# A change to a kernel

A Trainium2 kernel in raw Bass. Each change is traced through the code before it is run; then its result is given, and at the end why.

## The inputs

From the reference program:

~~~python
D_MODEL = 1024
BATCH = 1
SEQ = 256
DEPTH = 2
DEC_BATCH = 1
DEC_SEQ = 256
PAST_LEN = 128
GRID_W = 64
Q_BLOCK = 128
ROPE_THETA = 10000.0
EPS = 1e-6
N_HEADS_A = 8
N_KV_HEADS_A = 2
HEAD_DIM_A = 64
N_HEADS_B = 8
QK_NOPE_DIM = 64
QK_ROPE_DIM = 32
V_DIM_B = 64
Q_LORA = 256
KV_LORA = 128
WIDTH_A = N_HEADS_A * HEAD_DIM_A
WIDTH_B = N_HEADS_B * V_DIM_B
D_MIX = WIDTH_A + WIDTH_B
KV_WIDTH_A = N_KV_HEADS_A * HEAD_DIM_A
D_IN = WIDTH_A + 2 * KV_WIDTH_A + Q_LORA + KV_LORA + QK_ROPE_DIM
D_FF = 2816
CONV_W = 3
N_MOD = 6
kernel_name = "hybrid_gqa_mla_convffn_encoder"
_drawn_inputs = setup_inputs
def setup_inputs(seed: int = 0) -> dict:
    key = jax.random.key(seed)
    ks = jax.random.split(key, 24)
    f32 = jnp.float32
    def nrm(k, shape, scale):
        return jax.random.normal(k, shape, f32) * scale
    def gain(k, shape):
        return 1.0 + 0.02 * jax.random.normal(k, shape, f32)
    return {
        "x_prompt": nrm(ks[0], (BATCH, SEQ, D_MODEL), 1.0),
        "x_sample": nrm(ks[1], (DEC_BATCH, DEC_SEQ, D_MODEL), 1.0),
        "c_prompt": nrm(ks[2], (BATCH, D_MODEL), 1.0),
        "c_sample": nrm(ks[3], (DEC_BATCH, D_MODEL), 1.0),
        "w_ada": nrm(ks[4], (DEPTH, D_MODEL, N_MOD * D_MODEL), 0.02),
        "b_ada": nrm(ks[5], (DEPTH, N_MOD * D_MODEL), 0.01),
        "g_attn": gain(ks[6], (DEPTH, D_MODEL)),
        "w_in": nrm(ks[7], (DEPTH, D_MODEL, D_IN), D_MODEL ** -0.5),
        "g_q_a": gain(ks[8], (DEPTH, HEAD_DIM_A)),
        "g_k_a": gain(ks[9], (DEPTH, HEAD_DIM_A)),
        "g_cq": gain(ks[10], (DEPTH, Q_LORA)),
        "w_uq": nrm(ks[11], (DEPTH, Q_LORA, N_HEADS_B * (QK_NOPE_DIM + QK_ROPE_DIM)), Q_LORA ** -0.5),
        "g_ckv": gain(ks[12], (DEPTH, KV_LORA)),
        "w_ukv": nrm(ks[13], (DEPTH, KV_LORA, N_HEADS_B * (QK_NOPE_DIM + V_DIM_B)), KV_LORA ** -0.5),
        "g_out_a": gain(ks[14], (DEPTH, WIDTH_A)),
        "g_out_b": gain(ks[15], (DEPTH, WIDTH_B)),
        "w_o": nrm(ks[16], (DEPTH, D_MIX, D_MODEL), D_MIX ** -0.5),
        "g_ffn": gain(ks[17], (DEPTH, D_MODEL)),
        "w_up": nrm(ks[18], (DEPTH, D_MODEL, 2 * D_FF), D_MODEL ** -0.5),
        "conv_w": nrm(ks[19], (DEPTH, CONV_W, 2 * D_FF), CONV_W ** -0.5),
        "conv_b": nrm(ks[20], (DEPTH, 2 * D_FF), 0.01),
        "w_down": nrm(ks[21], (DEPTH, D_FF, D_MODEL), D_FF ** -0.5),
        "g_final": gain(ks[22], (D_MODEL,)),
    }
def setup_inputs(seed=0):
    import zlib
    import numpy as np
    out = dict(_drawn_inputs(seed))
    spreads = {}
    factors = {'g_attn': 8.0,
     'g_q_a': 8.0,
     'g_k_a': 8.0,
     'g_cq': 8.0,
     'g_ckv': 6.842,
     'g_out_a': 7.082,
     'g_out_b': 7.209,
     'g_ffn': 5.532,
     'conv_b': 8.0,
     'g_final': 2.821}
    for name, (base, spread) in spreads.items():
        noise = np.random.default_rng([zlib.crc32(name.encode()), seed]).standard_normal(out[name].shape)
        drawn = base * np.exp(spread * noise) if base else spread * noise
        out[name] = __import__('jax').numpy.asarray(drawn.astype(out[name].dtype))
    for name, factor in factors.items():
        out[name] = (out[name] * factor).astype(out[name].dtype)
    return out
~~~

## The kernel

This version passes the check below. Parts that the changes do not touch are left out, as marked.

~~~python
from contextlib import ExitStack
import concourse.bass as bass
import numpy as np
from concourse import mybir
F32 = mybir.dt.float32
F32R = mybir.dt.float32r
ALU = mybir.AluOpType
ACT = mybir.ActivationFunctionType
AX_X = mybir.AxisListType.X
P = 128
D_MODEL = 1024
DEPTH = 2
SEQ = 256
NSEQ = 2
T = NSEQ * SEQ
TT = T // P
KD = D_MODEL // P
# ... lines 18 to 21 left out
HD = 64
KV_HEADS = 2
NOPE = 64
ROT = 32
# ... lines 26 to 29 left out
FT = D_FF // P
N_MOD = 6
# ... lines 32 to 41 left out
SLOT = 1024
RING = 4
GROUPS = [8, 8, 6]
# ... lines 45 to 55 left out
SLOTS = _at
assert sum(GROUPS) == FT
PC_GATTN = 0
PC_GFFN = PC_GATTN + KD
PC_GOUT = PC_GFFN + KD
PC_GCQ = PC_GOUT + KD
PC_GCKV = PC_GCQ + 2
PC_BADA = PC_GCKV + 1
PC_CW = PC_BADA + N_MOD * KD
PC_CB = PC_CW + 3 * 2 * FT
NPC = PC_CB + 2 * FT
SHIFT_A, SCALE_A, GATE_A, SHIFT_F, SCALE_F, GATE_F = range(N_MOD)
PAIRS = [("a", s, (p, p + 4)) for s in range(NSEQ) for p in range(4)]
PAIRS += [("b", s, (h, h + 1)) for s in range(NSEQ) for h in range(0, HEADS, 2)]
NP = len(PAIRS)
NA = NP // 2
def pair_tile(j):
    group, _, heads = PAIRS[j]
# ... lines 74 to 79 left out
QK_BLOCKS = [(0, 0, 8), (1, 8, 2)]
# ... lines 81 to 84 left out
ADA_RING = 4
STREAMED = (2, 3)
N_PE = KD * len(STREAMED)
STREAM_ENDS = [4 * a + 3 for a in range(len(STREAMED))]
DVE_SLOTS = [(n, j) for n in range(len(ORDER)) if n not in STREAMED for j in range(KD)]
K_PE = KD + KD // 2
# ... lines 91 to 121 left out
    at = ADA_SLOT_AT[k - ADA_RING]
# ... lines 123 to 162 left out
    return use
HALF_BANKS = (4, 5, 2)
# ... lines 165 to 171 stand in the diff
        def sem(name):
            return ctx.enter_context(nc.semaphore(name))
        def put(name, shape, dt=F32, at=None):
            size = 4 * int(np.prod(shape[1:]))
            if at is None:
                at = base[0]
                base[0] += (size + 31) // 32 * 32
            return nc.alloc_sbuf_tensor_at(name, shape, dt, offset=at)
# ... lines 180 to 183 left out
        at_act = base[0]
# ... lines 185 to 189 left out
        ada_raw = put("ada_raw", [P, 4, SLOT])
        c_all = put("c_all", [P, NSEQ, SLOT])
        ada_prod = put("ada_prod", [P, SLOT])
        at_proj = base[0]
# ... lines 194 to 196 left out
        rstd = put("rstd", [P, TT])
        root = put("root", [P, TT])
        ssum = put("ssum", [P, T])
        mod = put("mod", [P, DEPTH, N_MOD, KD, NSEQ])
        cact = put("cact", [P, KD, NSEQ])
        par = put("par", [P, DEPTH, NPC])
# ... lines 203 to 205 left out
        ident = put("ident", [P, P])
        ones = put("ones", [P, P])
        eps = put("eps", [P, 1])
# ... lines 209 to 211 left out
        st_lat = put("st_lat", [P, 2, 8])
        st_qk = put("st_qk", [P, 2, 40])
        st_o = put("st_o", [P, 2, 8])
        nmx = put("nmx", [P, NP, 4])
        rsum = put("rsum", [P, NP, 4])
# ... lines 217 to 223 stand in the diff
        qn = put("qn", [P, HEADS // 2, T], at=at_h)
        qr = put("qr", [P, HEADS // 2, T], at=at_h + 8192)
# ... lines 226 to 237 left out
        ka_t = put("ka_t", [P, T], at=at_att + 18432)
        ssq_b = put("ssq_b", [P, T], at=at_att + 18432)
# ... lines 240 to 256 stand in the diff
        def stream_sums(a):
# ... lines 258 to 261 left out
        ps = ctx.enter_context(nc.psum_tensor("ps", [P, 8, 512], F32))
        def qk_stat(r, h0, nh):
            return st_qk[:, r, :].rearrange("p (t h) -> p t h", t=TT)[:, :, h0:h0 + nh]
# ... lines 265 to 275 left out
            return cg_sg[:, L, 1]
# ... lines 277 to 289 stand in the diff
        loaded = sem("loaded")
# ... lines 291 to 297 left out
        ada_landed = [sem(f"ada_landed{j}") for j in range(4)]
        ada_used = sem("ada_used")
        ada_streamed = sem("ada_streamed")
        c_padded = sem("c_padded")
# ... lines 302 to 304 left out
        c_ready = sem("c_ready")
        c_rows_ready = sem("c_rows_ready")
# ... lines 307 to 309 left out
        ssum_ready = sem("ssum_ready")
# ... lines 311 to 317 stand in the diff
        sq_q = sem("sq_q")
        lat_sq = sem("lat_sq")
# ... lines 320 to 324 left out
        qk_root = sem("qk_root")
# ... lines 326 to 363 left out
        def wait_full(eng, L, key, plus=0):
            eng.wait_ge(full[bank(key)], n_use(L, key) + 1 + plus)
        def wait_free(eng, L, key, plus=0):
# ... lines 367 to 382 left out
        def _(sp):
# ... lines 384 to 439 stand in the diff
            for n in range(RING, DEPTH * SLOTS):
# ... lines 441 to 445 left out
            for s, k0, k1 in stores:
                c = slice(s * SEQ, (s + 1) * SEQ)
                sp.wait_ge(y_done, KD * s + k1)
                sp.dma_start(y_t[:, k0:k1, c], x[:, k0:k1, c]).then_inc(stored, 16)
            sp.wait_ge(stored, 16 * len(stores))
        @block.gpsimd
        def _(pool):
            nc.gpsimd.memset(ones[:], 1.0)
            nc.gpsimd.memset(eps[:], EPS)
# ... lines 455 to 461 stand in the diff
                c = slice(q * SLOT // 4, (q + 1) * SLOT // 4)
# ... lines 463 to 522 left out
        def _(pe):
            mm = nc.tensor.matmul
            pe.sem_inc(slot_free, RING - 1)
            def slot(L, s):
                pe.wait_ge(split_done, L * SLOTS + s + 1)
# ... lines 528 to 536 left out
            def norm_sums(n, s):
                pe.wait_ge(ssum_ready, 2 * (n - 1) + s + 1)
                for t in range(2):
                    last = mm(ps[:, 6 + s, SEQ + t:SEQ + t + 1], ssum[:, (2 * s + t) * P:(2 * s + t + 1) * P], ones[:, 0:1],
# ... lines 541 to 547 stand in the diff
                last.then_inc(roots_full, 1)
# ... lines 549 to 607 left out
                    last.then_inc(full[bank(key)], 1)
# ... lines 609 to 626 stand in the diff
                for half in range(2):
# ... lines 628 to 650 stand in the diff
                    return product(out, [r[:, k, t * P:t * P + P] for r in (h_hi, h_lo)], w, first, last, release)
                if L == 0:
                    for k in range(KD):
# ... lines 654 to 666 stand in the diff
                            j = slot(L, S_IN + S_CHUNK[0] + k // 2)
# ... lines 668 to 787 left out
                def prob_transposes(j):
                    if j == 0:
                        for p in (1, 2):
                            pe.wait_ge(free[bank(("key", p))], n_use(L, ("key", p)) + 1)
                    pe.wait_ge(pt_ready, NP * L + j)
                    pe.wait_ge(rows_scaled, NP * L + j + 1)
                    for u in range(2):
                        for q in range(2):
                            for k in range(2):
                                last = nc.tensor.transpose(ps[:, PT_BANK + u, k * SEQ + q * P:k * SEQ + q * P + P],
                                                           prob[:, j % 2, 2 * u + q, k * P:k * P + P], ident[:])
                                if j == 0 and u + q + k == 0:
                                    last.then_inc(slot_free, 1)
                    last.then_inc(pt_full, 1)
# ... lines 802 to 832 left out
                def group_spread(n):
                    pe.wait_ge(group_root, 3 * L + n + 1)
                    for t in GROUP_TILES[n]:
                        at = (t - GROUP_TILES[n][0]) * P
                        last = mm(ps[:, SUM_BANK[n], at:at + P], st_o[:, 0, GROUP_AT[n] + t:GROUP_AT[n] + t + 1].broadcast_to([P, P]),
                                  ident[:], start=True, stop=True)
# ... lines 839 to 845 stand in the diff
                    for r in range(2):
                        k = K_PE + 2 * h + r
                        pe.wait_ge(ada_landed[k % 4], 16 * (k // 4 + 1))
# ... lines 849 to 862 left out
                for i in range(NP + 3):
# ... lines 864 to 875 left out
                        expand_keys(3)
# ... lines 877 to 886 stand in the diff
                        group_sums(0)
# ... lines 888 to 953 left out
        def _(act):
            A = nc.scalar.activation
            prepared = [0]
            def prepare(func):
                n = prepared[0]
                prepared[0] += 1
# ... lines 960 to 967 stand in the diff
                c = slice(s * SEQ, (s + 1) * SEQ)
                if k0 == 0:
                    act.wait_ge(mod_ready, max(ADA_NUMBER[(L, sc)], ADA_NUMBER[(L, sh)]) + 1)
                for k in range(k0, k1):
                    act.wait_ge(xn_ready, 16 * n + 8 * s + k + 1)
                    A(h_hi[:, k, c], xn[:, k % 4, c], ACT.Identity, bias=mod[:, L, sh, k, s:s + 1]).then_inc(h_hi_ready, 1)
            def square(n, e):
# ... lines 975 to 981 left out
                A(sq_x[:, e % 2, c], x[:, m, c], ACT.Square).then_inc(sq_ready, 1)
# ... lines 983 to 1009 left out
            def split_hi(L, s):
                n = L * SLOTS + s
                if n < DEPTH * SLOTS:
                    hi_slot(n % RING, n, 16 * (n // RING + 1))
            def group_roots(L, n):
# ... lines 1015 to 1019 left out
                A(st_o[:, 0, at], st_o[:, 1, at], ACT.Exp, scale=-0.5).then_inc(group_root, 1)
            def output_hi(L, e):
                k, c, hi, _ = event(e)
                act.wait_ge(on_ready, N_EVENTS * L + e + 1)
                nc.scalar.copy(hi, o_t[:, k, c]).then_inc(on_hi_ready, 1)
# ... lines 1025 to 1065 stand in the diff
                    split_hi(L, s)
# ... lines 1067 to 1073 stand in the diff
                      scale=par[:, L, PC_GCQ + i:PC_GCQ + i + 1]).then_inc(ct_hi_ready, 1)
                def take_keys_values(b):
                    wait_full(act, L, ("kv", b))
                    kv2 = ps[:, b, :].rearrange("p (t c) -> p t c", t=2)
                    A(sq_k[:, 2 * b:2 * b + 2, :], kv2[:, :, 0:P], ACT.Square).then_inc(qk_sq, 1)
                    nc.scalar.copy(va[:, 2 * b:2 * b + 2, :, 0:HD],
                                   kv2[:, :, P:2 * P].rearrange("p t (g d) -> p t g d", g=2)).then_inc(va_ready, 1)
                for t in range(TT):
                    wait_full(act, L, ("proj", 0, t))
                    A(sq_qk[:, t, :], ps[:, t, :], ACT.Square).then_inc(qk_sq, 1)
# ... lines 1084 to 1088 left out
                for t in range(TT):
                    wait_full(act, L, ("proj", 1, t))
                    A(junk[:, 0:Q_LORA], ps[:, 4 + t, 0:Q_LORA], ACT.Square, scale=Q_LORA ** -0.5,
                      accum_out=st_lat[:, 0, t:t + 1])
                    nc.scalar.drain()
# ... lines 1094 to 1100 stand in the diff
                    latent_hi(i)
                take_keys_values(1)
                def take_nope(p):
                    key = ("uq", p)
                    wait_full(act, L, key)
                    A(qn[:, p, :], ps[:, bank(key), :], ACT.Identity, scale=QK_B ** -0.5).then_inc(free[bank(key)], 1)
# ... lines 1107 to 1113 stand in the diff
                latent_hi(2)
                split_hi(L, S_WO)
# ... lines 1116 to 1139 left out
                for i in range(NP + 2):
# ... lines 1141 to 1146 left out
                    if i < NP:
                        act.wait_ge(max_ready, NP * L + i + 1)
                        for c in range(4):
                            A(prob[:, i % 2, c, :], ps[:, S_BANK[i % 2] + c // 2, (c % 2) * SEQ:(c % 2 + 1) * SEQ],
                              ACT.Exp, bias=nmx[:, i, c:c + 1], accum_out=rsum[:, i, c:c + 1]).then_inc(exp_ready, 1)
                    if L == 0 and 0 <= i - 1 < 4 * len(STREAMED):
# ... lines 1153 to 1155 left out
                        nc.scalar.copy(part_sb(i - 1), ps[:, QT_BANK, 0:SEQ]).then_inc(part_taken, 1)
# ... lines 1157 to 1163 left out
                for e in range(KD // 2, KD):
                    output_hi(L, e)
# ... lines 1166 to 1172 stand in the diff
                    square(2 * L + 1, e)
                norm(2 * L + 1, L, S_WO + KD)
                split_hi(L, S_UP[0] + 4)
                prepare(ACT.Silu)
                for g, n in enumerate(GROUPS):
                    first = sum(GROUPS[:g])
                    with act.Fori(0, n // 2) as it:
                        for e in range(2):
                            tile = L * FT + first + e
                            for half in range(2):
# ... lines 1183 to 1185 left out
                                A(u_sb[:, e, half, :], ps[:, bank(key), :], ACT.Identity,
                                  bias=par[:, L, bass.ds(ft + PC_CB, 1)],
                                  scale=par[:, L, bass.ds(ft + (PC_CW + 2 * FT), 1)]).then_inc(mid_tap, 1)
                            act.wait_ge(taps_done, 2 * it + (tile + 1))
                            A(sil[:, e, :], u_sb[:, e, 1, :], ACT.Silu).then_inc(sil_ready, 1)
                            act.wait_ge(af_ready, 2 * it + (tile + 1))
                            nc.scalar.copy(a_hi[:, bass.ds(2 * it + e, 1), :], af[:, e:e + 1, :]).then_inc(a_hi_ready, 1)
# ... lines 1193 to 1200 left out
                    else:
                        for e in range(N_UPD - 4):
# ... lines 1203 to 1209 stand in the diff
        def _(dve):
            V = nc.vector
            taken = [KD]
            def landed(n, j):
                dve.wait_ge(ada_landed[j % 4], 16 * (stream(n, j) // 4 + 1))
# ... lines 1215 to 1248 left out
            def ada_half_slot(n, q):
# ... lines 1250 to 1254 left out
                for t in range(2):
                    for s in range(NSEQ):
                        V.scalar_tensor_tensor(out=ada_prod[:, 512 * s:512 * s + 512],
                                               in0=ada_raw[:, q % 4, 512 * t:512 * t + 512], scalar=1.0,
                                               in1=ps[:, 6 + s, :], op0=ALU.mult, op1=ALU.mult,
                                               accum_out=part[:, half, 2 * (q % 4) + t, s:s + 1])
                    V.drain()
                dve.sem_inc(ada_used, 1)
# ... lines 1263 to 1266 left out
            def finish(L, v, total):
                m = mod[:, L, v, :, :]
                bias = par[:, L, PC_BADA + v * KD:PC_BADA + (v + 1) * KD]
                V.tensor_tensor(m, total, bias.rearrange("p (k o) -> p k o", o=1).broadcast_to([P, KD, NSEQ]), ALU.add)
                V.drain()
                if v in (SCALE_A, SCALE_F):
# ... lines 1273 to 1275 left out
                    V.tensor_tensor(m, m, par[:, L, g0:g0 + KD].rearrange("p (k o) -> p k o", o=1).broadcast_to(
# ... lines 1277 to 1285 stand in the diff
                if k == 0:
                    dve.wait_ge(roots_full, 2 * n + s + 1)
                V.scalar_tensor_tensor(out=xn[:, k % 4, c], in0=x[:, k, c],
                                       scalar=mod[:, L, (SCALE_A, SCALE_F)[half], k, s:s + 1],
                                       in1=ps[:, 6 + s, 0:SEQ], op0=ALU.mult, op1=ALU.mult).then_inc(xn_ready, 1)
            def residual(n, s, k):
# ... lines 1292 to 1294 left out
                V.scalar_tensor_tensor(out=h_lo[:, k, c], in0=xn[:, k % 4, c],
                                       scalar=mod[:, L, (SHIFT_A, SHIFT_F)[half], k, s:s + 1],
                                       in1=h_hi[:, k, c].bitcast(F32), op0=ALU.add, op1=ALU.subtract).then_inc(h_ready, 1)
# ... lines 1298 to 1303 left out
            def norm(n, key, half_key, gate, between):
# ... lines 1305 to 1324 left out
                    between(e)
# ... lines 1326 to 1332 stand in the diff
                add_square(n, KD + 1)
                first(2, 3)
# ... lines 1335 to 1341 left out
                dve.sem_inc(ssum_ready, 1)
# ... lines 1343 to 1349 stand in the diff
                    final(1, 0, KD)
            def final(s, k0, k1):
                c = slice(s * SEQ, (s + 1) * SEQ)
                if k0 == 0:
                    dve.wait_ge(roots_full, 4 * DEPTH + s + 1)
                    dve.wait_ge(loaded, 16 * N_LOADS)
                for k in range(k0, k1):
                    V.scalar_tensor_tensor(out=x[:, k, c], in0=x[:, k, c], scalar=gfin[:, k:k + 1], in1=ps[:, 6 + s, 0:SEQ],
                                           op0=ALU.mult, op1=ALU.mult).then_inc(y_done, 1)
            def output_scaled(L, e):
                k, c, _, _ = event(e)
                if e % (KD // 2) == 0:
                    dve.wait_ge(group_full, 3 * L + e // (KD // 2) + 1)
                V.scalar_tensor_tensor(out=o_t[:, k, c], in0=o_t[:, k, c], scalar=par[:, L, PC_GOUT + k:PC_GOUT + k + 1],
                                       in1=sum_view(e // (KD // 2)), op0=ALU.mult, op1=ALU.mult).then_inc(on_ready, 1)
# ... lines 1365 to 1385 left out
            def update_x(L, key, k, v, plus=0, done=True):
                wait_full(dve, L, key, plus)
                for s in range(NSEQ):
                    c = slice(s * SEQ, (s + 1) * SEQ)
                    if type(k) is int:
                        xs, gate = x[:, k, c], mod[:, L, v, k, s:s + 1]
                    else:
                        xs, gate = x[:, bass.ds(k, 1), c], mod[:, L, v, bass.ds(k, 1), s]
                    V.scalar_tensor_tensor(out=xs, in0=ps[:, bank(key), c], scalar=gate, in1=xs,
                                           op0=ALU.mult, op1=ALU.add)
                V.drain()
# ... lines 1397 to 1444 stand in the diff
                    V.scalar_tensor_tensor(out=h_lo[:, k, c], in0=xn[:, k % 4, c], scalar=mod[:, 0, SHIFT_A, k, s:s + 1],
                                           in1=h_hi[:, k, c].bitcast(F32), op0=ALU.add,
# ... lines 1447 to 1449 left out
            for L in range(DEPTH):
# ... lines 1451 to 1463 left out
                def rotate(b):
# ... lines 1465 to 1485 left out
                    for t in range(TT):
                        V.tensor_tensor(head_tile(b, t), head_tile(b, t), rope_tmp[:, t, 0:nh * HD], ALU.add)
# ... lines 1488 to 1495 stand in the diff
                                        st_qk[:, 0, :].rearrange("p (t h o) -> p t h o", t=TT, o=1)[:, t, h0:h0 + nh, :]
                                        .broadcast_to([P, nh, HD]), ALU.mult)
# ... lines 1498 to 1502 left out
                for t in range(TT):
# ... lines 1504 to 1511 stand in the diff
                                    ALU.mult)
# ... lines 1513 to 1525 left out
                four = [r[:].rearrange("p t (o d) -> p t o d", o=1).broadcast_to([P, TT, 4, ROT]) for r in (kr_cos, kr_tmp)]
# ... lines 1527 to 1540 left out
                for p in range(HEADS // 2):
                    key = ("uq", HEADS // 2 + p)
                    wait_full(dve, L, key)
                    V.tensor_tensor(halves(qr[:, p, :]), halves(ps[:, bank(key), :]),
                                    tq[:].rearrange("p (o t) -> p o t", o=1).broadcast_to([P, NSEQ, SEQ]), ALU.mult)
                    V.drain()
# ... lines 1547 to 1554 stand in the diff
                    dve.sem_inc(c_padded, 1)
# ... lines 1556 to 1559 left out
                def take_fill(j):
                    dve.wait_ge(qt_full, NA * L + j + 1)
                    if j >= 2:
                        dve.wait_ge(s_full, NP * L + j - 1)
# ... lines 1564 to 1703 left out
def _pack(inp):
    f = {k: np.asarray(v) for k, v in inp.items()}
    xs = np.concatenate([f["x_prompt"].reshape(SEQ, D_MODEL), f["x_sample"].reshape(SEQ, D_MODEL)], 0)
# ... lines 1707 to 1716 stand in the diff
        for q in range(KD):
# ... lines 1718 to 1723 stand in the diff
    ada = np.stack([ada[n, j] for _, n, j in order])
    slots = np.zeros((DEPTH, SLOTS, P, SLOT), np.float32)
# ... lines 1726 to 1737 left out
        at = S_IN + S_CHUNK[c]
# ... lines 1739 to 1752 left out
    first = 0
# ... lines 1754 to 1760 left out
    par = [_columns(f["g_attn"], KD), _columns(f["g_ffn"], KD),
           _columns(f["g_out_a"][:, mix], KD // 2), _columns(f["g_out_b"], KD // 2),
           _columns(f["g_cq"], 2), _columns(f["g_ckv"], 1), _columns(f["b_ada"], N_MOD * KD),
# ... lines 1764 to 1771 stand in the diff
    return {k: np.ascontiguousarray(v) for k, v in ins.items()}
# ... lines 1773 to 1778 left out
    y = nc.dram_tensor("y_t", (P, KD, T), F32, kind="ExternalOutput").ap()
# ... lines 1780 to 1783 left out
~~~

## The check

Each version is built for the chip and then run in the instruction-level simulator with its race detector on. The run must end, and the outputs must be finite and agree with the reference within bounds. A version can fail by a data race, a semaphore race, a deadlock, NaN or inf, wrong values, a read of memory that it has not written, or a refusal by the build. The simulator fills memory that was never written with NaN and refuses most reads of bytes that still belong to an earlier tile. The race detector takes semaphore waits and drains, with what follows from them, as order. Queue order serves between TensorE's matmuls and transposes, except in the row-tile case below; on another engine it does not order a compute instruction's write after an earlier compute instruction's read, whatever the distance. It also counts as data races, when nothing orders them, two engines on one PSUM bank and 32-partition quadrant, reads included; two matmuls from different row tiles of one tiling mode into one bank and quadrant; and two Pool instructions in which different Q7 cores both read or both write the same 16 partitions, the cores being counted from each operand's start partition. A wait on an engine's compute instruction covers its earlier compute instructions. Most reads of SBUF or PSUM bytes last written under another tensor's name are refused, padding included.

## Change 1, to the kernel above

~~~diff
--- before.py
+++ after.py
@@ -165,7 +165,7 @@
 KEY_BANKS = (7, 4, 5, 7)
 USES = [0] * 8
 USE = [plan_banks(L, USES) for L in range(DEPTH)]
-def encoder_kernel(nc, x_t, x_rows, c_t, c_rows, w_slots, shift_slots, ada_slots, params, g_qk, g_fin, tables, q_table, ident_d, y_t):
+def encoder_kernel(nc, x_t, c_t, c_rows, w_slots, first_slots, ada_slots, params, g_qk, g_fin, tables, q_table, ident_d, y_t):
     ctx = ExitStack()
     with ctx:
         base = [16512]
@@ -217,7 +217,7 @@
         rinv = put("rinv", [P, NP, 4])
         va = put("va", [P, TT, KV_HEADS, HD])
         tq = put("tq", [P, SEQ])
-        scale1 = put("scale1", [P, KD])
+        sel_t = put("sel_t", [P, NSEQ])
         part = put("part", [P, 2, KD, NSEQ])
         unread = put("unread", [P, 6 * DEPTH + 1])
         assert base[0] <= nc.sbuf_usable_end, base[0]
@@ -240,17 +240,18 @@
         kr_pad = put("kr_pad", [P, TT, 4, ROT], at=at_att + 20480)
         kr_cos = put("kr_cos", [P, TT, ROT], at=at_att + 22528)
         o_sq = put("o_sq", [P, 2, SEQ], at=at_att + 22528)
-        shift0 = put("shift0", [P, KD, SLOT], at=at_act)
+        first_raw = put("first_raw", [P, KD, SLOT], at=at_act)
         xn = put("xn", [P, 4, T], at=at_o)
         sq_x = put("sq_x", [P, 2, T], at=at_o + 10240)
         junk = put("junk", [P, 512], at=at_o)
-        x_tok = put("x_tok", [P, TT, D_MODEL], at=at_proj)
+        sq0 = put("sq0", [P, KD, T], at=at_proj)
         c_row = put("c_row", [P, D_MODEL], at=at_h)[0:NSEQ, :]
         sq_qk = put("sq_qk", [P, TT, HEADS * HD], at=at_o)
         rope_tmp = put("rope_tmp", [P, TT, HEADS * HD], at=at_o + 8192)
         sq_k = proj[:, :, C_V:C_V + P]
         c_pad = ada_prod[:, 0:KD * 32].rearrange("p (k c) -> p k c", k=KD)
-        sel = scale1[:, 0:NSEQ]
+        sel = sel_t[:]
+        scale_bias = part[:, 1].rearrange("p k s -> p (k s)")[:, 0:KD]
         def part_sb(h):
             at = KD * 32 + h % 3 * SEQ
             return ada_prod[:, at:at + SEQ]
@@ -277,13 +278,18 @@
         cos_b = tab[:, 0, 2 * HD:].rearrange("p (e d) -> p e d", e=2)
         sin_b = tab[:, 1, 2 * HD:].rearrange("p (e d) -> p e d", e=2)
         c_landed = sem("c_landed")
-        shift0_landed = [sem(f"shift0_landed{k}") for k in range(KD)]
-        shift_full = sem("shift_full")
-        shift_done = sem("shift_done")
+        first_landed = [sem(f"first_landed{k}") for k in range(KD)]
+        columns_full = sem("columns_full")
+        columns_taken = sem("columns_taken")
+        vector_full = sem("vector_full")
+        vector_done = sem("vector_done")
+        scale_bias_ready = sem("scale_bias_ready")
         par_first_landed = sem("par_first_landed")
         par_landed = sem("par_landed")
         x_landed = [sem(f"x_landed{q}") for q in range(KD // 2)]
-        rows_landed = [sem(f"rows_landed{t}") for t in range(TT)]
+        sq0_ready = sem("sq0_ready")
+        sq0_summed = sem("sq0_summed")
+        sums0_full = sem("sums0_full")
         row_ready = sem("row_ready")
         rows_full = sem("rows_full")
         ident_landed = sem("ident_landed")
@@ -311,7 +317,6 @@
         sums_full = sem("sums_full")
         roots_full = sem("roots_full")
         rstd_ready = sem("rstd_ready")
-        root_ready = sem("root_ready")
         xn_ready = sem("xn_ready")
         h_hi_ready = sem("h_hi_ready")
         h_ready = sem("h_ready")
@@ -384,56 +389,44 @@
             def load_ada(n_vec, kt):
                 k = KD * n_vec + kt
                 before = k - ADA_RING
-                if K_PE <= before < K_PE + N_PE:
+                if 0 <= before < KD:
+                    sp.wait_ge(columns_full, before + 1)
+                elif K_PE <= before < K_PE + N_PE:
                     sp.wait_ge(ada_streamed, before - K_PE + 1)
-                else:
-                    sp.wait_ge(ada_used, ADA_RING + before + 1 - (N_PE if before >= K_PE else 0))
+                elif before >= 0:
+                    sp.wait_ge(ada_used, before - KD + 1 - (N_PE if before >= K_PE else 0))
                 sp.dma_start(ada_raw[:, kt % 4, :], ada_slots[k]).then_inc(ada_landed[kt % 4], 16)
             def load_slot(n):
                 j = n % RING
                 sp.wait_ge(raw_free, n + 1)
                 sp.dma_start(w_raw[:, j, :], w_slots[n]).then_inc(raw_landed[j], 16)
-            def load_shift(k):
-                sp.dma_start(shift0[:, k, :], shift_slots[k]).then_inc(shift0_landed[k], 16)
+            def load_first(j):
+                sp.dma_start(first_raw[:, j, :], first_slots[j]).then_inc(first_landed[j], 16)
+                load_ada(0, j)
             def load_x(q):
                 sp.dma_start(x[:, 2 * q:2 * q + 2, :], x_t[:, 2 * q:2 * q + 2, :]).then_inc(x_landed[q], 16)
-            def load_rows(t):
-                sp.dma_start(x_tok[:, t, :], x_rows[:, t, :]).then_inc(rows_landed[t], 16)
             sp.dma_start(cact[:], c_t).then_inc(c_landed, 16)
             sp.dma_start(c_row, c_rows).then_inc(c_landed, 16)
             sp.dma_start(ident[:], ident_d).then_inc(ident_landed, 16)
-            load_ada(0, 0)
             sp.dma_start(par[:, 0, 0:PC_FIRST], params[:, 0, 0:PC_FIRST]).then_inc(par_first_landed, 16)
-            load_shift(0)
-            load_ada(0, 1)
-            load_rows(0)
+            load_x(0)
             load_slot(0)
-            load_rows(1)
-            load_ada(0, 2)
-            load_rows(2)
-            load_rows(3)
-            load_shift(1)
-            load_x(0)
-            load_ada(0, 3)
-            load_shift(2)
+            for q in range(1, KD // 2):
+                load_x(q)
+            load_first(0)
+            load_first(1)
             load_slot(1)
-            load_x(1)
-            load_ada(0, 4)
-            load_shift(3)
+            load_first(2)
+            load_first(3)
             load_slot(2)
-            load_ada(0, 5)
-            load_shift(4)
-            load_x(2)
-            load_ada(0, 6)
-            load_shift(5)
+            load_first(4)
+            load_first(5)
             load_slot(3)
-            load_ada(0, 7)
-            load_shift(6)
+            load_first(6)
+            load_first(7)
             sp.dma_start(gqk[:], g_qk).then_inc(tables_landed, 16)
             sp.dma_start(tab[:], tables).then_inc(tables_landed, 16)
             sp.dma_start(tq[:], q_table).then_inc(q_table_landed, 16)
-            load_x(3)
-            load_shift(7)
             sp.dma_start(par[:, 0, PC_FIRST:], params[:, 0, PC_FIRST:]).then_inc(par_landed, 16)
             sp.dma_start(par[:, 1, :], params[:, 1, :]).then_inc(par_landed, 16)
             sp.dma_start(gfin[:], g_fin).then_inc(loaded, 16)
@@ -455,7 +448,6 @@
             nc.gpsimd.drain()
             pool.sem_inc(const_ready, 1)
             pool.sem_inc(raw_free, RING)
-            pool.wait_ge(c_ready, 1)
             def lo_quarter(j, n, q):
                 if q == 0:
                     pool.wait_ge(hi_done, n + 1)
@@ -541,7 +533,7 @@
                               start=True, stop=True)
                 last.then_inc(sums_full, 1)
             def norm_roots(n, s):
-                pe.wait_ge(rstd_ready, 2 * n + s + 1)
+                pe.wait_ge(rstd_ready, 2 * (n - 1) + s + 1)
                 for t in range(2):
                     last = mm(ps[:, 6 + s, t * P:t * P + P], rstd[:, 2 * s + t:2 * s + t + 1].broadcast_to([P, P]), ident[:],
                               start=True, stop=True)
@@ -609,18 +601,8 @@
             def keep_warm(n, b):
                 for _ in range(n):
                     mm(ps[:, b, P:2 * P], ones[:], ones[:], start=True, stop=True)
-            def keep_warm_by_columns(b):
-                two = ones[:].rearrange("p (o c) -> p o c", o=1).broadcast_to([P, 2, P])
-                four = ones[:].rearrange("p (o c) -> p o c", o=1).broadcast_to([P, 4, P])
-                for _ in range(4):
-                    for u in range(2):
-                        mm(ps[64 * u:64 * u + 64, b, 0:2 * P], ones[:, 0:64], two, start=True, stop=True)
-                for _ in range(2):
-                    for u in range(4):
-                        mm(ps[32 * u:32 * u + 32, b, :], ones[:, 0:32], four, start=True, stop=True)
-                keep_warm(4, b)
             pe.wait_ge(const_ready, 1)
-            keep_warm(8, 5)
+            keep_warm(6, 5)
             pe.wait_ge(ident_landed, 16)
             pe.wait_ge(row_ready, 1)
             for s in range(NSEQ):
@@ -628,23 +610,34 @@
                     last = mm(ps[:, 2 * s + half, :], ident[0:NSEQ, s:s + 1].broadcast_to([NSEQ, P]),
                               c_row[:, 512 * half:512 * half + 512], start=True, stop=True)
                 last.then_inc(rows_full, 1)
-            pe.wait_ge(c_ready, 1)
-            def shift_tile(j):
-                pe.wait_ge(shift0_landed[j], 16)
+            def columns(j):
+                b = 4 + j % 2
+                pe.wait_ge(first_landed[j], 16)
+                pe.wait_ge(ada_landed[j % 4], 16 * (j // 4 + 1))
                 if j >= 2:
-                    pe.wait_ge(shift_done, j - 1)
-                for k in range(KD):
-                    last = mm(ps[:, 4 + j % 2, 0:NSEQ], shift0[:, j, k * P:k * P + P], cact[:, k, :], start=(k == 0),
-                              stop=(k == KD - 1))
-                last.then_inc(shift_full, 1)
+                    pe.wait_ge(vector_done, j - 1)
+                for r in range(2):
+                    raw = first_raw[:, j, :] if r == 0 else ada_raw[:, j % 4, :]
+                    for g in range(4):
+                        last = mm(ps[32 * g:32 * g + 32, b, 0:2 * P], c_pad[:, 4 * r + g, :], raw[:, g * 2 * P:(g + 1) * 2 * P],
+                                  start=r == 0, stop=r == 1)
+                last.then_inc(columns_full, 1)
+            def column_sums(j):
+                b = 4 + j % 2
+                pe.wait_ge(columns_taken, j + 1)
+                for f in range(2):
+                    at = 2 * P + f * NSEQ
+                    last = mm(ps[:, b, at:at + NSEQ], part_sb(j)[:, f * P:f * P + P], sel, start=True, stop=True)
+                last.then_inc(vector_full, 1)
+            pe.wait_ge(c_padded, 1)
+            columns(0)
+            pe.wait_ge(sq0_summed, 1)
+            for s in range(NSEQ):
+                mm(ps[:, 6 + s, 0:SEQ], ones[:], sq0[:, 0, s * SEQ:(s + 1) * SEQ], start=True, stop=True).then_inc(sums0_full, 1)
+            column_sums(0)
+            columns(1)
+            pe.wait_ge(c_rows_ready, NSEQ)
             for L in range(DEPTH):
-                if L == 0:
-                    shift_tile(0)
-                    keep_warm_by_columns(5)
-                    for s in range(NSEQ):
-                        norm_roots(0, s)
-                    shift_tile(1)
-                    pe.wait_ge(c_rows_ready, NSEQ)
                 def part(c, j, k, t, out, first, last, release=0):
                     _, width, n = CHUNKS[c]
                     w = [r[:, j, k % n * width:(k % n + 1) * width] for r in (w_hi, w_lo)]
@@ -654,13 +647,18 @@
                         if k % 2 == 0:
                             j = slot(L, S_IN + S_CHUNK[0] + k // 2)
                         for t in range(TT):
+                            if t == 2:
+                                if k == 0:
+                                    column_sums(1)
+                                if k + 2 < KD:
+                                    columns(k + 2)
                             pe.wait_ge(h_ready, 2 * k + t // 2 + 1)
                             last = part(0, j, k, t, ps[:, t, 0:CHUNKS[0][1]], k == 0, k == KD - 1,
                                         int(t == 0 and k % 2 == 0))
                             if k == KD - 1:
                                 last.then_inc(full[t], 1)
                         if k + 2 < KD:
-                            shift_tile(k + 2)
+                            column_sums(k + 2)
                 for s in range(NSEQ if L > 0 else 0):
                     for k in range(KD):
                         if k % 2 == 0:
@@ -839,7 +837,7 @@
                     last.then_inc(group_full, 1)
                 def stream_products(h):
                     if h == 0:
-                        pe.wait_ge(c_padded, 1)
+                        pe.wait_ge(c_padded, 2)
                     if h + 2 < NA:
                         pe.wait_ge(qt_ready, h + 3)
                     pe.wait_ge(part_taken, h)
@@ -877,10 +875,10 @@
                     if i == NP + 1:
                         out_part(L, 0, (0, 1))
                         group_sums(1)
+                    if 0 <= i - 2 < NP:
+                        prob_transposes(i - 2)
                     if 0 <= i - 3:
                         outputs(i - 3) if i < NP + 2 else None
-                    if 0 <= i - 2 < NP:
-                        prob_transposes(i - 2)
                     if L == 0 and 0 <= i - 1 < 4 * len(STREAMED):
                         stream_products(i - 1)
                     if i == NA + 3:
@@ -960,8 +958,9 @@
                 A(unread[:, n:n + 1], eps[:], func)
             def root_of_norm(n, s):
                 act.wait_ge(sums_full, 2 * (n - 1) + s + 1)
-                A(root[:, 2 * s:2 * s + 2], ps[:, 6 + s, SEQ:SEQ + 2], ACT.Sqrt, bias=eps[:],
-                  scale=1.0 / D_MODEL).then_inc(root_ready, 1)
+                A(root[:, 2 * s:2 * s + 2], ps[:, 6 + s, SEQ:SEQ + 2], ACT.Ln, bias=eps[:], scale=1.0 / D_MODEL)
+                nc.scalar.drain()
+                A(rstd[:, 2 * s:2 * s + 2], root[:, 2 * s:2 * s + 2], ACT.Exp, scale=-0.5).then_inc(rstd_ready, 1)
             def make_h(n, s, k0, k1):
                 L, half = divmod(n, 2)
                 sh, sc = (SHIFT_A, SCALE_A) if half == 0 else (SHIFT_F, SCALE_F)
@@ -1025,41 +1024,51 @@
             act.wait_ge(c_landed, 32)
             A(c_row, c_row, ACT.Silu).then_inc(row_ready, 1)
             A(cact[:], cact[:], ACT.Silu).then_inc(c_ready, 1)
+            nc.scalar.preload_act_table_set("natural_log_exp_and_others")
             act.wait_ge(const_ready, 1)
-            for s in range(NSEQ):
-                act.wait_ge(rows_full, s + 1)
-                nc.scalar.copy(c_all[:, s, :].rearrange("p (b c) -> p b c", b=2), ps[:, 2 * s:2 * s + 2, :]
-                               ).then_inc(c_rows_ready, 1)
-            prepare(ACT.Sqrt)
-            def square_rows(t):
-                act.wait_ge(rows_landed[t], 16)
-                A(x_tok[:, t, :], x_tok[:, t, :], ACT.Square, accum_out=st_o[:, 0, t:t + 1])
-                nc.scalar.drain()
-            def take_shift(j):
-                act.wait_ge(shift_full, j + 1)
-                A(mod[:, 0, SHIFT_A, j, :], ps[:, 4 + j % 2, 0:NSEQ], ACT.Identity,
+            def square_x(q):
+                act.wait_ge(x_landed[q], 16)
+                A(sq0[:, 2 * q:2 * q + 2, :], x[:, 2 * q:2 * q + 2, :], ACT.Square).then_inc(sq0_ready, 1)
+            def take_columns(j):
+                act.wait_ge(columns_full, j + 1)
+                nc.scalar.copy(part_sb(j), ps[:, 4 + j % 2, 0:2 * P]).then_inc(columns_taken, 1)
+            def take_vectors(j):
+                at = 2 * P
+                act.wait_ge(vector_full, j + 1)
+                A(mod[:, 0, SCALE_A, j, :], ps[:, 4 + j % 2, at + NSEQ:at + 2 * NSEQ], ACT.Identity,
+                  bias=scale_bias[:, j:j + 1], scale=par[:, 0, PC_GATTN + j:PC_GATTN + j + 1])
+                A(mod[:, 0, SHIFT_A, j, :], ps[:, 4 + j % 2, at:at + NSEQ], ACT.Identity,
                   bias=par[:, 0, PC_BADA + SHIFT_A * KD + j:PC_BADA + SHIFT_A * KD + j + 1])
                 nc.scalar.drain()
-                act.sem_inc(shift_done, 1)
-            square_rows(0)
-            act.wait_ge(par_first_landed, 16)
-            take_shift(0)
-            split_hi(0, 0)
-            for t in range(1, TT):
-                square_rows(t)
-            A(root[:], st_o[:, 0, 0:TT], ACT.Sqrt, bias=eps[:], scale=1.0 / D_MODEL).then_inc(root_ready, 2)
-            for k in range(KD):
+                act.sem_inc(vector_done, 1)
+            def first_hi(k):
                 for s in range(NSEQ):
                     c = slice(s * SEQ, (s + 1) * SEQ)
                     act.wait_ge(xn_ready, 2 * k + s + 1)
                     A(h_hi[:, k, c], xn[:, k % 4, c], ACT.Identity,
                       bias=mod[:, 0, SHIFT_A, k, s:s + 1]).then_inc(h_hi_ready, 1)
-                if k in (1, 3, 5):
-                    split_hi(0, 1 + k // 2)
-                if k + 1 < KD:
-                    take_shift(k + 1)
-                if k == 6:
-                    split_hi(0, 4)
+            square_x(0)
+            split_hi(0, 0)
+            for q in range(1, KD // 2):
+                square_x(q)
+            take_columns(0)
+            for s in range(NSEQ):
+                sums = ps[:, 6 + s, 0:SEQ]
+                act.wait_ge(sums0_full, s + 1)
+                A(sums, sums, ACT.Ln, bias=eps[:], scale=1.0 / D_MODEL)
+                nc.scalar.drain()
+                A(sums, sums, ACT.Exp, scale=-0.5).then_inc(roots_full, 1)
+            act.wait_ge(scale_bias_ready, 1)
+            take_vectors(0)
+            first_hi(0)
+            take_columns(1)
+            for k in range(KD - 1):
+                take_vectors(k + 1)
+                first_hi(k + 1)
+                if k in (0, 1, 3, 5):
+                    split_hi(0, {0: 1, 1: 2, 3: 3, 5: 4}[k])
+                if k + 2 < KD:
+                    take_columns(k + 2)
             act.wait_ge(par_landed, 32)
             for L in range(DEPTH):
                 for s in range(4 if L > 0 else 5, 7):
@@ -1067,7 +1076,9 @@
                 def root_of_heads(b):
                     _, h0, nh = QK_BLOCKS[b]
                     act.wait_ge(qk_ms, len(QK_BLOCKS) * L + b + 1)
-                    A(qk_stat(1, h0, nh), qk_stat(0, h0, nh), ACT.Sqrt, bias=eps[:], scale=1.0 / HD).then_inc(qk_root, 1)
+                    A(qk_stat(1, h0, nh), qk_stat(0, h0, nh), ACT.Ln, bias=eps[:], scale=1.0 / HD)
+                    nc.scalar.drain()
+                    A(qk_stat(0, h0, nh), qk_stat(1, h0, nh), ACT.Exp, scale=-0.5).then_inc(qk_root, 1)
                 def latent_hi(i):
                     wait_full(act, L, ("lat", i))
                     A(latent(0, i), latent_bank(i), ACT.Identity,
@@ -1094,7 +1105,9 @@
                     A(junk[:, 0:KV_LORA], ps[:, 4 + t, Q_LORA:Q_LORA + KV_LORA], ACT.Square, scale=KV_LORA ** -0.5,
                       accum_out=st_lat[:, 0, 4 + t:5 + t])
                     nc.scalar.drain()
-                A(st_lat[:, 1, :], st_lat[:, 0, :], ACT.Sqrt, bias=eps[:]).then_inc(lat_sq, 1)
+                A(st_lat[:, 1, :], st_lat[:, 0, :], ACT.Ln, bias=eps[:])
+                nc.scalar.drain()
+                A(st_lat[:, 0, :], st_lat[:, 1, :], ACT.Exp, scale=-0.5).then_inc(lat_sq, 1)
                 split_hi(L, 11)
                 take_keys_values(0)
                 for i in range(2):
@@ -1107,7 +1120,6 @@
                 take_nope(0)
                 root_of_heads(1)
                 take_nope(1)
-                nc.scalar.preload_act_table_set("natural_log_exp_and_others")
                 split_hi(L, S_UKV)
                 take_nope(2)
                 take_nope(3)
@@ -1166,7 +1178,6 @@
                 group_roots(L, 2)
                 for e in range(KD, N_EVENTS):
                     output_hi(L, e)
-                prepare(ACT.Sqrt)
                 for e in range(N_UPD - 4):
                     if e < TAIL:
                         split_hi(L, S_WO + 4 + e)
@@ -1203,7 +1214,7 @@
                             if e < TAIL - 1:
                                 split_hi(L, S_DOWN[g] + 5 + e)
                             if e == TAIL:
-                                prepare(ACT.Sqrt)
+                                nc.scalar.preload_act_table_set("natural_log_exp_and_others")
                             square(2 * L + 2, e)
                         norm(2 * L + 2, L, S_DOWN[g] + KD)
         @block.vector
@@ -1277,9 +1288,6 @@
                         [P, KD, NSEQ]), ALU.mult)
                     V.drain()
                 dve.sem_inc(mod_ready, 1)
-            def root_inverse(n, s):
-                dve.wait_ge(root_ready, 2 * n + s + 1)
-                V.reciprocal(rstd[:, 2 * s:2 * s + 2], root[:, 2 * s:2 * s + 2]).then_inc(rstd_ready, 1)
             def scaled(n, s, k):
                 L, half = divmod(n, 2)
                 c = slice(s * SEQ, (s + 1) * SEQ)
@@ -1326,7 +1334,6 @@
                 add_square(n, KD - 1)
                 dve.sem_inc(ssum_ready, 1)
                 update(KD)
-                root_inverse(n, 0)
                 add_square(n, KD)
                 update(KD + 1)
                 first(0, 2)
@@ -1343,7 +1350,6 @@
                 first(6, KD)
                 if n < 2 * DEPTH:
                     residual(n, 0, KD - 1)
-                root_inverse(n, 1)
                 if n < 2 * DEPTH:
                     second_sequence(n)
                 else:
@@ -1397,48 +1403,40 @@
                 dve.sem_inc(free[bank(key)], 1)
                 if done:
                     dve.sem_inc(x_upd, 1)
-            dve.sem_inc(ada_used, 4)
-            def scale_sum(k, s):
-                if s == 0:
-                    dve.wait_ge(ada_landed[k % 4], 16 * (k // 4 + 1))
-                if k == 0:
-                    dve.wait_ge(c_rows_ready, s + 1)
-                V.scalar_tensor_tensor(out=ada_prod[:], in0=ada_raw[:, k % 4, :], scalar=1.0, in1=c_all[:, s, :],
-                                       op0=ALU.mult, op1=ALU.mult, accum_out=part[:, 0, k, s:s + 1])
+            V.memset(c_pad, 0.0)
+            dve.wait_ge(ident_landed, 16)
+            V.tensor_reduce(out=sel, in_=ident[:].rearrange("p (j c) -> p c j", j=4)[:, 0:NSEQ, :], op=ALU.add, axis=AX_X)
+            V.drain()
+            dve.wait_ge(c_ready, 1)
+            V.tensor_copy(c_pad[:, :, 0:NSEQ], cact[:])
+            V.drain()
+            dve.sem_inc(c_padded, 1)
+            dve.wait_ge(par_first_landed, 16)
+            V.tensor_scalar(scale_bias, par[:, 0, PC_BADA + SCALE_A * KD:PC_BADA + (SCALE_A + 1) * KD], 1.0, None, ALU.add)
+            V.drain()
+            V.tensor_tensor(scale_bias, scale_bias, par[:, 0, PC_GATTN:PC_GATTN + KD], ALU.mult)
+            V.drain()
+            dve.sem_inc(scale_bias_ready, 1)
+            for q in range(KD // 2):
+                dve.wait_ge(sq0_ready, q + 1)
+                for k in (2 * q, 2 * q + 1):
+                    if k > 0:
+                        V.tensor_tensor(sq0[:, 0, :], sq0[:, 0, :], sq0[:, k, :], ALU.add)
+                        V.drain()
+            dve.sem_inc(sq0_summed, 1)
+            for s in range(NSEQ):
+                dve.wait_ge(rows_full, s + 1)
+                V.tensor_copy(c_all[:, s, :].rearrange("p (b c) -> p b c", b=2), ps[:, 2 * s:2 * s + 2, :])
                 V.drain()
-                if s == NSEQ - 1:
-                    dve.sem_inc(ada_used, 1)
-            def scale_end(k):
-                V.tensor_scalar(mod[:, 0, SCALE_A, k, :], part[:, 0, k, :], scale1[:, k:k + 1],
-                                par[:, 0, PC_GATTN + k:PC_GATTN + k + 1], ALU.add, ALU.mult)
-                V.drain()
-            scale_sum(0, 0)
-            scale_sum(1, 0)
-            scale_sum(0, 1)
-            scale_sum(1, 1)
-            dve.wait_ge(par_first_landed, 16)
-            V.tensor_scalar(scale1[:], par[:, 0, PC_BADA + SCALE_A * KD:PC_BADA + (SCALE_A + 1) * KD], 1.0, None, ALU.add)
-            V.drain()
-            for k in range(2):
-                scale_end(k)
-            for s in range(NSEQ):
-                scale_sum(2, s)
-            scale_end(2)
-            for s in range(NSEQ):
-                root_inverse(0, s)
-            for s in range(NSEQ):
-                dve.wait_ge(roots_full, s + 1)
+                dve.sem_inc(c_rows_ready, 1)
             for k in range(KD):
-                if k % 2 == 0:
-                    dve.wait_ge(x_landed[k // 2], 16)
+                dve.wait_ge(vector_done, k + 1)
                 for s in range(NSEQ):
                     c = slice(s * SEQ, (s + 1) * SEQ)
+                    if k == 0:
+                        dve.wait_ge(roots_full, s + 1)
                     V.scalar_tensor_tensor(out=xn[:, k % 4, c], in0=x[:, k, c], scalar=mod[:, 0, SCALE_A, k, s:s + 1],
                                            in1=ps[:, 6 + s, 0:SEQ], op0=ALU.mult, op1=ALU.mult).then_inc(xn_ready, 1)
-                if 1 <= k < KD - 2:
-                    for s in range(NSEQ):
-                        scale_sum(k + 2, s)
-                    scale_end(k + 2)
                 for s in range(NSEQ):
                     c = slice(s * SEQ, (s + 1) * SEQ)
                     dve.wait_ge(h_hi_ready, 2 * k + s + 1)
@@ -1488,8 +1486,6 @@
                 def scale_heads(b):
                     w, h0, nh = QK_BLOCKS[b]
                     dve.wait_ge(qk_root, len(QK_BLOCKS) * L + b + 1)
-                    V.reciprocal(qk_stat(0, h0, nh), qk_stat(1, h0, nh))
-                    V.drain()
                     for t in range(TT):
                         V.tensor_tensor(proj[:, t, C_Q + h0 * HD:C_Q + (h0 + nh) * HD].rearrange("p (h d) -> p h d", d=HD),
                                         head_tile(b, t).rearrange("p (h d) -> p h d", d=HD),
@@ -1504,8 +1500,6 @@
                     dve.sem_inc(free[t], 1)
                 ada_at(L, ("in", 1))
                 dve.wait_ge(lat_sq, L + 1)
-                V.reciprocal(st_lat[:, 0, :], st_lat[:, 1, :])
-                V.drain()
                 for t in range(TT):
                     V.tensor_scalar(proj[:, t, C_CQ:C_CKV], ps[:, 4 + t, C_CQ:C_CKV], st_lat[:, 0, t:t + 1], None, ALU.mult)
                     V.tensor_scalar(proj[:, t, C_CKV:C_KR], ps[:, 4 + t, C_CKV:C_KR], st_lat[:, 0, 4 + t:5 + t], None,
@@ -1547,8 +1541,6 @@
                     dve.sem_inc(free[bank(key)], 1)
                 def pad_c():
                     V.memset(c_pad, 0.0)
-                    V.tensor_reduce(out=sel, in_=ident[:].rearrange("p (j c) -> p c j", j=4)[:, 0:NSEQ, :], op=ALU.add,
-                                    axis=AX_X)
                     V.drain()
                     V.tensor_copy(c_pad[:, :, 0:NSEQ], cact[:])
                     V.drain()
@@ -1707,10 +1699,9 @@
     x_t = xs.T.reshape(KD, P, T).transpose(1, 0, 2)
     cs = np.concatenate([f["c_prompt"], f["c_sample"]], 0)
     c_t = cs.reshape(NSEQ, KD, P).transpose(2, 1, 0)
-    x_rows = xs.reshape(TT, P, D_MODEL).transpose(1, 0, 2)
-    first = f["w_ada"][0].reshape(KD, P, N_MOD, KD, P).transpose(2, 3, 1, 0, 4).reshape(N_MOD, KD, P, SLOT)
+    first = f["w_ada"][0].reshape(2, 4, P, N_MOD, KD, P)[:, :, :, [SHIFT_A, SCALE_A]].transpose(0, 4, 2, 1, 3, 5)
+    first_tiles = first.reshape(2, KD, P, SLOT)
     ada = f["w_ada"].reshape(DEPTH, D_MODEL, N_MOD, KD, P).transpose(0, 2, 3, 4, 1)
-    shift = first[SHIFT_A]
     ada = ada[[L for L, _ in ORDER], [v for _, v in ORDER]]
     halved = ada.reshape(-1, KD // 2, 2, P, 2, SLOT // 2).transpose(0, 4, 1, 3, 2, 5).copy()
     for n in HALVED:
@@ -1718,6 +1709,7 @@
             ada[n, q] = halved[n, ada_half(n, q), q % 4].reshape(P, SLOT)
     by_rows = f["w_ada"].reshape(DEPTH, 2, 4, P, N_MOD, 4, SEQ).transpose(0, 4, 5, 1, 3, 2, 6)
     by_rows = by_rows.reshape(DEPTH, N_MOD, KD, P, SLOT)
+    ada[0] = first_tiles[1]
     for n in STREAMED:
         ada[n] = by_rows[ORDER[n]]
     order = sorted(((stream(n, j), n, j) for n in range(len(ORDER)) for j in range(KD)))
@@ -1764,8 +1756,8 @@
            _columns(f["conv_w"], 2 * FT).reshape(P, DEPTH, 6 * FT), _columns(f["conv_b"], 2 * FT)]
     gqk = np.stack([f["g_q_a"], f["g_k_a"]], 1)
     ins = {
-        "x_t": x_t, "x_rows": x_rows, "c_t": c_t, "c_rows": cs, "w_slots": slots.reshape(DEPTH * SLOTS, P, SLOT),
-        "shift_slots": shift, "ada_slots": ada,
+        "x_t": x_t, "c_t": c_t, "c_rows": cs, "w_slots": slots.reshape(DEPTH * SLOTS, P, SLOT),
+        "first_slots": first_tiles[0], "ada_slots": ada,
         "params": np.concatenate(par, -1), "g_qk": np.broadcast_to(gqk, (P, *gqk.shape)),
         "g_fin": _columns(f["g_final"], KD), "tables": _tables(), "q_table": _query_table(), "ident": np.eye(P, dtype=np.float32),
     }
~~~

### Trace

1. The hunks in order.
 - Inputs: `x_rows` and `shift_slots` go, `first_slots` comes.
 - Buffers: `sel_t` for `scale1`; `first_raw` at `at_act`; `sq0` at `at_proj`; `scale_bias` over `part[:, 1]`.
 - Semaphores: `columns_*`, `vector_*`, `sq0_*`, `sums0_full` added; `root_ready` and `shift_*` removed.
 - SP: new load order and ring waits. Pool: the `c_ready` wait goes.
 - PE: `columns`/`column_sums` in banks 4 and 5, sums in 6 and 7, `c_padded` 2, and `prob_transposes` moved before `outputs`.
 - ACT: roots by Ln/Exp, new prologue. DVE: reciprocals go, prologue rewritten.
 - Packing: `first_tiles`, `ada[0]`.

2. Layout. `first` reshapes rows as (r, g, p), takes SHIFT then SCALE, and transposes to (r, tile, p, g, f, c), so slot element is g·256 + f·128 + c. `columns` uses `raw[:, g * 2 * P:(g + 1) * 2 * P]` with `c_pad[:, 4 * r + g, :]`, so row chunk 4r+g meets its own c. Output is partitions 32g..32g+31, columns 0..255. `sel[p, c]` is 1 where p mod 32 = c, so `column_sums` adds the four groups: columns 256,257 are shift, 258,259 scale. `take_vectors` reads `at + NSEQ` for scale. col·g + (b+1)·g equals the former (col + b + 1)·g. The values agree.

3. Does `start=r == 0` of one group erase another in the same bank? The Trainium skill's PSUM page says a first matmul clears bits in its bank over the quadrants it writes. Each g writes one quadrant, so r=1 accumulates onto its own r=0. These are column tiles with all 128 contraction rows, not different row tiles. All 128 partitions of 0..255 are written before `take_columns` reads them.

4. Bank hand-offs. Bank 4, j=0: PE writes, `columns_full` 1; ACT copies, `columns_taken` 1; PE writes 256..259, `vector_full` 1; ACT reads and drains, `vector_done` 1; `columns(2)` waits `vector_done` 1. For j=7 the wait is 6, tile 5's reads. After the loop, chunk 1 uses bank 4+t; PE has passed `h_ready` 16, and DVE issued k=7 after `vector_done` 8. `part_sb` has three places: `take_columns(3)` follows `take_vectors(2)`, beyond tile 0's sums. No two engines meet in one bank here.

5. Can the prologue lock? PE: `columns(0)`, sums, `column_sums(0)`, `columns(1)`. ACT: squares, split of slot 0, `take_columns(0)`, both roots, `take_vectors(0)`, `first_hi(0)`, `take_columns(1)`. DVE sums squares, copies c rows, then waits `vector_done` 1. Each wait's source is earlier on its queue.
 In PE's k=0, `column_sums(1)` comes after t=0,1, needing only `h_ready` 1; ACT's `take_vectors(1)` needs that. `columns(2)` follows, ACT takes it after splitting slot 1, then `column_sums(2)`. Middle trip k=3: `columns(5)` waits `vector_done` 4, supplied by `take_vectors(3)`. Last at k=5: `columns(7)` waits 6, and `column_sums(7)` waits `columns_taken` 8, given at ACT's k=5 after `split_hi(0, 4)`.

6. Could SP hold up that split? `load_ada(0, 4)` waits `columns_full` 1, index 7 waits 4, index 8 waits 5, index 11 waits 8. `columns(7)` needs tiles up to 5, not slot 4. Index 12 waits `ada_used` 1, after DVE's tile loop; its place against `load_slot(4)` is unprinted. Formerly it waited 13, the first slot after scale's twelve counts, and the split also preceded the last `h_hi`, so that dependency is the same. Index 32: before = 28, so 28−8+1−16 = 5; DVE slots 8..11 give four, and 28 is the fifth. The counts agree.

7. DVE lost drains in the tile loop. Does `xn[:, k % 4, c]` at k=4 overwrite a DVE read from k=0 unordered? DVE waits `vector_done` 5. That follows `column_sums(4)` at the end of PE's k=2, after `h_ready` 6, which covers the h_lo reads of k=0..2. At k=7, `column_sums(7)` follows k=5, covering k=3. ACT's reads are covered by `h_hi_ready`. The chain replaces the lost drains.

8. Removed landing waits. DVE reads `x` without `x_landed`, but `sq0_ready` 4 follows ACT's waits on all four quarters. ACT reads `par` without `par_first_landed`, but `scale_bias_ready` follows DVE's wait. PE reads `c_pad` and `sel` after `c_padded` 1, behind drains. `c_row` reads are finished before `h_hi`, since ACT waited `sums0_full`. DVE overwrites `part[:, 1]` and `ada_prod` only after `vector_done` 8, the last ACT and PE uses.

9. `sq0` takes 8·512·4 = 16384 bytes, the size of `x_tok` in its place; `first_raw` equals `shift0`. DVE drains each addition into `sq0[:, 0]`. Bank 6+s is written by PE, then Ln in place, drain, Exp, and only Exp counts `roots_full`. Both are fp32. DVE waits s+1.

10. Later roots. `rstd_ready` now counts from n=1, and `norm_roots` subtracts 1. `roots_full` still has 2 for n=0, from ACT, and PE's n=1 counts come long after DVE's first waits. Ln with 1/D_MODEL, drain, Exp with −0.5 equals the reciprocal root. The heads and latents write `qk_stat(0)` and `st_lat[:, 0]`, which DVE reads after `qk_root` and `lat_sq`. Losing DVE's wait on `root_ready` leaves the `roots_full` wait in `scaled`, which reaches the same sums. The table preload precedes these roots in both layers.

11. Swap in the pair loop. At i=3 PE now does `prob_transposes(1)` before `outputs(0)`. It waits `pt_ready` NP·L+1 and `rows_scaled` NP·L+2. `pt_full` for pair 1 no longer proves `outputs(0)` complete. Is the SBUF copy of the transposes a single buffer, which evacuating pair 1 could then overwrite? `prob` alternates by `j % 2`; with two copies, pair 2 replaces pair 0 after i=4, behind `outputs(0)`. The copy's indexing, `outputs`, and DVE's waits are left out, so neither a clash nor a cycle can be shown. At i = NP+1 the calls are `prob_transposes(NP-1)`, then `outputs(NP-2)`; no call is lost.

12. `c_padded` rises to 2 in `pad_c`, and `stream_products` waits 2; `sel_t` keeps its value. Nothing followed fails. The riskiest printed access is `xn` reuse, closed by `dve.wait_ge(vector_done, k + 1)`; the remaining doubt is the swapped transposes. The forecast is a pass.

Verdict before the run: it passes the check (chance of passing: 73 in 100).

### Result

The version failed with a data race.

~~~text
RaceCondition: Single-core race (core 0)
READ(ps) without proper synchronization with prior op WRITE(ps) which is DVE instruction #60, but this READ is only synchronized with DVE instructions through #59.
Prior Instruction I-8624 : DVE TensorTensor out=[dt.float32@ps_set:[[4096, 128], [1, 512]]] in=[dt.float32@ps_set:[[4096, 128], [1, 512]], dt.float32@rope_tmp_112_set:[[2048, 128], [1, 512]]] op=AluOpType.add 
Current Instruction I-8629 : DVE TensorTensor wait:S[qk_root]>=1 out=[dt.float32@proj_60_set+416:[[4736, 128], [1, 512]]] in=[dt.float32@ps_set:[[4096, 128], [1, 512]], dt.float32@st_qk_77_set:[[80, 128], [1, 8], [0, 64]]] op=AluOpType.mult 
~~~

## Trying a fix

The READ of `ps` is I-8629, the first multiply of `scale_heads(0)`: it waits on `qk_root` 1 and reads 512 columns of bank 0. The WRITE is I-8624, the t = 0 add of `rotate(0)` into `head_tile(b, t)`, DVE instruction #60; the read is ordered only through #59. The ACT work behind `qk_root` depends on the sums of squares, not on these adds, so that wait does not cover them. Before the change, `V.reciprocal` and `V.drain()` stood between the adds and the multiplies; the change deleted both, and the drain was still needed. A repair has to complete DVE's earlier writes before the multiplies. A drain in `scale_heads` serves both blocks. The latent scaling after `lat_sq` lost its drain in the same way, so its order after earlier DVE work is restored too.

~~~diff
--- before.py
+++ after.py
@@ -1487,4 +1487,5 @@
                     w, h0, nh = QK_BLOCKS[b]
                     dve.wait_ge(qk_root, len(QK_BLOCKS) * L + b + 1)
+                    V.drain()
                     for t in range(TT):
                         V.tensor_tensor(proj[:, t, C_Q + h0 * HD:C_Q + (h0 + nh) * HD].rearrange("p (h d) -> p h d", d=HD),
@@ -1501,4 +1502,5 @@
                 ada_at(L, ("in", 1))
                 dve.wait_ge(lat_sq, L + 1)
+                V.drain()
                 for t in range(TT):
                     V.tensor_scalar(proj[:, t, C_CQ:C_CKV], ps[:, 4 + t, C_CQ:C_CKV], st_lat[:, 0, t:t + 1], None, ALU.mult)
~~~

The drain stands after all four rotation adds and before the first multiply, for either block and either layer, so write #60 is complete when its bank is read. The second drain restores the old order before the latent scaling. No semaphore count and no buffer changes, and a drain waits only for earlier DVE work. The remaining risk is a later fault hidden by this one, chiefly the swapped `prob_transposes` and `outputs`, whose buffer handling is unprinted. Chance of passing: 82 in 100.

The patched version passed the check.

The run confirms that a drain ahead of the multiplies cures the race; the patched version was not run on a chip. "Depends on the sums of squares, not on these adds" guesses at the left-out lines that raise `qk_ms`; the message itself shows that the read, with its wait on `qk_root`, is ordered only through #59. The drain after `lat_sq` was not tested alone: the two scalings there read PE's banks and ACT's `st_lat`, so no printed pair needs it.

## Why change 1 failed

The check takes waits and drains as order, and between two compute instructions of one engine queue order alone serves only on TensorE, the row-tile case apart. Before the change, the `V.drain()` behind the reciprocal protected the scaling loop.

On a chip, the Trainium skill's Vector engine page measured stale reads between consecutive DVE ops without a semaphore; one intervening DVE op removed them. In the first block three further DVE operations stand between each add and its multiply, so harm there is unclear.

The trace in hindsight. Step 10 went wrong. It treated the removed reciprocals only as a question of values and of who writes `qk_stat(0)`, "which DVE reads after `qk_root` and `lat_sq`". It did not ask what else the deleted `V.drain()` ordered, though the add into `head_tile(b, t)` and the loop that reads it are both printed. Nor did it ask which DVE instructions `qk_root` covers.

Step 7 asked this very question for the tile loop's lost drains, but it was not repeated for the drains deleted in `scale_heads` and after the `st_lat` reciprocal. For the latter the printed lines show no pair that needs it.

Step 11 left its doubt about `prob_transposes` open; the patched version keeps that order and passes the check. Step 12 was wrong in turn: it called the `xn` reuse the riskiest printed access and left only the transposes in doubt, while the unordered pair stood in printed lines.

To carry over. When an edit removes a `V.drain()`, list the earlier DVE writes that the drain completed with every later DVE access to those bytes, and the earlier DVE reads with every later DVE write to them; where a `dve.sem_inc` relied on that drain, list also the accesses of the engines that wait for it. A remaining wait on another engine's semaphore covers only the DVE compute instructions or drains that the counted instruction was itself ordered after, directly or through a chain of waits, and the compute that came before them on DVE's queue.
